# Moving five weight-residue splits of the first FFN pair from the Vector engine to GpSimd, and pulling the FFN norm's square-sum and root forward

A Trainium2 kernel in raw Bass, reviewed for correctness before it was run.

## The reference

~~~python
import math
import jax, jax.numpy as jnp
from jax import lax
import numpy as np
D_MODEL = 2048
BATCH = 1
SEQ = 512
DEPTH = 1
DEC_BATCH = 8
DEC_SEQ = 1
PAST_LEN = 1024
PAGE_SIZE = 128
MIX_WIDTH = D_MODEL
HEAD_DIM = 128
SB_HEADS = (MIX_WIDTH // 2) // HEAD_DIM
CM_DIM = 128
CM_HEADS = (MIX_WIDTH - SB_HEADS * HEAD_DIM) // CM_DIM
SB_W = SB_HEADS * HEAD_DIM
CM_W = CM_HEADS * CM_DIM
IN_W = 3 * SB_W + 2 * CM_W
CHUNK = 128
Q_BLOCK = 128
D_FF = ((8 * D_MODEL // 3 + 255) // 256) * 256
PLE_DIM = 256
EPS = 1e-6
SB_SCALE = 1.0 / math.sqrt(HEAD_DIM)
SB_BIAS_MIN = 2.0
SB_BIAS_MAX = 8.0
kernel_name = "hymba_stickbreak_chunkmlp_decode_step"
def rmsnorm(x, g):
    xf = x.astype(jnp.float32)
    y = xf * lax.rsqrt(jnp.mean(xf * xf, axis=-1, keepdims=True) + EPS)
    return (y * g.astype(jnp.float32)).astype(x.dtype)
def layernorm(x, g, b):
    xf = x.astype(jnp.float32)
    mu = jnp.mean(xf, axis=-1, keepdims=True)
    xc = xf - mu
    y = xc * lax.rsqrt(jnp.mean(xc * xc, axis=-1, keepdims=True) + EPS)
    return (y * g.astype(jnp.float32) + b.astype(jnp.float32)).astype(x.dtype)
def mixer_inputs(h, g_mix, w_in, g_q, g_k, sgu_ln_g, sgu_ln_b):
    B, L, _ = h.shape
    z = rmsnorm(h, g_mix) @ w_in
    q, k, v, u, vc = jnp.split(z, [SB_W, 2 * SB_W, 3 * SB_W, 3 * SB_W + CM_W], axis=-1)
    q = rmsnorm(q.reshape(B, L, SB_HEADS, HEAD_DIM), g_q)
    k = rmsnorm(k.reshape(B, L, SB_HEADS, HEAD_DIM), g_k)
    v = v.reshape(B, L, SB_HEADS, HEAD_DIM)
    u = jax.nn.gelu(u, approximate=False).reshape(B, L, CM_HEADS, CM_DIM)
    vc = jax.nn.gelu(vc, approximate=False).reshape(B, L, CM_HEADS, CM_DIM)
    vc = layernorm(vc, sgu_ln_g, sgu_ln_b)
    return q, k, v, u, vc
def stick_breaking(q, k, v, sb_bias, q_pos, k_pos):
    z = jnp.einsum('bqhd,bkhd->bhqk', q.astype(jnp.float32), k.astype(jnp.float32)) * SB_SCALE
    z = z + sb_bias.astype(jnp.float32)[None, :, None, None]
    causal = k_pos[None, :] < q_pos[:, None]
    log_keep = jnp.where(causal, jax.nn.log_sigmoid(-z), 0.0)
    after = lax.cumsum(log_keep, axis=3, reverse=True) - log_keep
    a = jnp.where(causal, jnp.exp(jax.nn.log_sigmoid(z) + after), 0.0)
    return jnp.einsum('bhqk,bkhd->bqhd', a, v.astype(jnp.float32)).astype(v.dtype)
def stick_breaking_prompt(q, k, v, sb_bias):
    B, L, H, D = q.shape
    nb = L // Q_BLOCK
    qb = q.reshape(B, nb, Q_BLOCK, H, D).transpose(1, 0, 2, 3, 4)
    pos = jnp.arange(L, dtype=jnp.int32)
    qpos_b = pos.reshape(nb, Q_BLOCK)
    out = lax.map(lambda args: stick_breaking(args[0], k, v, sb_bias, args[1], pos), (qb, qpos_b))
    return out.transpose(1, 0, 2, 3, 4).reshape(B, L, H, D)
def chunk_mlp(u, vn, w_s, b_s):
    B, L, H, D = vn.shape
    pad = (-L) % CHUNK
    vp = jnp.pad(vn, ((0, 0), (0, pad), (0, 0), (0, 0)))
    nc = (L + pad) // CHUNK
    vch = vp.reshape(B, nc, CHUNK, H, D)
    mask = jnp.tril(jnp.ones((CHUNK, CHUNK), dtype=bool))
    wm = jnp.where(mask[None], w_s, 0.0)
    mixed = jnp.einsum('hts,bcshd->bcthd', wm, vch) + b_s.T[:, :, None]
    mixed = mixed.reshape(B, nc * CHUNK, H, D)[:, :L]
    return (u * mixed).astype(u.dtype)
def layer_out(h, o_sb, o_cm, p, g_out_sb, g_out_cm, w_out, g_ffn, w_gate, w_up, w_down,
              g_ple, w_ple_gate, w_ple_proj):
    B, L, _ = h.shape
    o = jnp.concatenate([rmsnorm(o_sb.reshape(B, L, SB_W), g_out_sb),
                         rmsnorm(o_cm.reshape(B, L, CM_W), g_out_cm)], axis=-1)
    h = h + o @ w_out
    f = rmsnorm(h, g_ffn)
    h = h + (jax.nn.silu(f @ w_gate) * (f @ w_up)) @ w_down
    h = h + jax.nn.sigmoid(rmsnorm(h, g_ple) @ w_ple_gate) * (p @ w_ple_proj)
    return h
def setup_inputs(seed: int = 0) -> dict:
    key = jax.random.key(seed)
    ks = jax.random.split(key, 32)
    n_pages = PAST_LEN // PAGE_SIZE
    n_used = DEC_BATCH * n_pages
    n_phys = n_used + max(1, n_used // 4)
    def nrm(k, shape, s):
        return jax.random.normal(k, shape, jnp.float32) * s
    def gain(k, shape):
        return 1.0 + 0.1 * jax.random.normal(k, shape, jnp.float32)
    page_table = jax.random.permutation(ks[4], n_phys)[:n_used].reshape(DEC_BATCH, n_pages).astype(jnp.int32)
    sb_bias = (-jnp.linspace(SB_BIAS_MIN, SB_BIAS_MAX, SB_HEADS, dtype=jnp.float32)[None, :]
               + nrm(ks[25], (DEPTH, SB_HEADS), 0.1))
    return {
        "x_prompt": nrm(ks[0], (BATCH, SEQ, D_MODEL), 1.0),
        "x_sample": nrm(ks[1], (DEC_BATCH, DEC_SEQ, D_MODEL), 1.0),
        "cache_k": nrm(ks[2], (DEPTH, n_phys, PAGE_SIZE, SB_HEADS, HEAD_DIM), 1.0),
        "cache_v": nrm(ks[3], (DEPTH, n_phys, PAGE_SIZE, SB_HEADS, HEAD_DIM), 1.0),
        "page_table": page_table,
        "p_prompt": nrm(ks[5], (DEPTH, BATCH, SEQ, PLE_DIM), 1.0),
        "p_sample": nrm(ks[6], (DEPTH, DEC_BATCH, DEC_SEQ, PLE_DIM), 1.0),
        "g_mix": gain(ks[7], (DEPTH, D_MODEL)),
        "w_in": nrm(ks[8], (DEPTH, D_MODEL, IN_W), D_MODEL ** -0.5),
        "g_q": gain(ks[9], (DEPTH, HEAD_DIM)),
        "g_k": gain(ks[10], (DEPTH, HEAD_DIM)),
        "sb_bias": sb_bias,
        "sgu_ln_g": gain(ks[11], (DEPTH, CM_HEADS, CM_DIM)),
        "sgu_ln_b": nrm(ks[12], (DEPTH, CM_HEADS, CM_DIM), 0.02),
        "w_s": nrm(ks[13], (DEPTH, CM_HEADS, CHUNK, CHUNK), CHUNK ** -0.5),
        "b_s": gain(ks[14], (DEPTH, CM_HEADS, CHUNK)),
        "g_out_sb": gain(ks[15], (DEPTH, SB_W)),
        "g_out_cm": gain(ks[16], (DEPTH, CM_W)),
        "w_out": nrm(ks[17], (DEPTH, MIX_WIDTH, D_MODEL), MIX_WIDTH ** -0.5),
        "g_ffn": gain(ks[18], (DEPTH, D_MODEL)),
        "w_gate": nrm(ks[19], (DEPTH, D_MODEL, D_FF), D_MODEL ** -0.5),
        "w_up": nrm(ks[20], (DEPTH, D_MODEL, D_FF), D_MODEL ** -0.5),
        "w_down": nrm(ks[21], (DEPTH, D_FF, D_MODEL), D_FF ** -0.5),
        "g_ple": gain(ks[22], (DEPTH, D_MODEL)),
        "w_ple_gate": nrm(ks[23], (DEPTH, D_MODEL, D_MODEL), D_MODEL ** -0.5),
        "w_ple_proj": nrm(ks[24], (DEPTH, PLE_DIM, D_MODEL), PLE_DIM ** -0.5),
    }
def reference(x_prompt, x_sample, cache_k, cache_v, page_table, p_prompt, p_sample,
              g_mix, w_in, g_q, g_k, sb_bias, sgu_ln_g, sgu_ln_b, w_s, b_s, g_out_sb, g_out_cm,
              w_out, g_ffn, w_gate, w_up, w_down, g_ple, w_ple_gate, w_ple_proj):
    dec_b, dec_len = x_sample.shape[0], x_sample.shape[1]
    past_len = page_table.shape[1] * cache_k.shape[2]
    q_pos_s = past_len + jnp.arange(dec_len, dtype=jnp.int32)
    k_pos_s = jnp.arange(past_len + dec_len, dtype=jnp.int32)
    hp, hs = x_prompt, x_sample
    kp_l, vp_l, ks_l, vs_l, cs_l = [], [], [], [], []
    for i in range(DEPTH):
        qp, kp, vp, up, cp = mixer_inputs(hp, g_mix[i], w_in[i], g_q[i], g_k[i], sgu_ln_g[i], sgu_ln_b[i])
        o_sb_p = stick_breaking_prompt(qp, kp, vp, sb_bias[i])
        o_cm_p = chunk_mlp(up, cp, w_s[i], b_s[i])
        hp = layer_out(hp, o_sb_p, o_cm_p, p_prompt[i], g_out_sb[i], g_out_cm[i], w_out[i],
                       g_ffn[i], w_gate[i], w_up[i], w_down[i], g_ple[i], w_ple_gate[i], w_ple_proj[i])
        qs, kn, vn, us, cs = mixer_inputs(hs, g_mix[i], w_in[i], g_q[i], g_k[i], sgu_ln_g[i], sgu_ln_b[i])
        k_past = cache_k[i][page_table].reshape(dec_b, past_len, SB_HEADS, HEAD_DIM)
        v_past = cache_v[i][page_table].reshape(dec_b, past_len, SB_HEADS, HEAD_DIM)
        k_all = jnp.concatenate([k_past.astype(kn.dtype), kn], axis=1)
        v_all = jnp.concatenate([v_past.astype(vn.dtype), vn], axis=1)
        o_sb_s = stick_breaking(qs, k_all, v_all, sb_bias[i], q_pos_s, k_pos_s)
        o_cm_s = chunk_mlp(us, cs, w_s[i], b_s[i])
        hs = layer_out(hs, o_sb_s, o_cm_s, p_sample[i], g_out_sb[i], g_out_cm[i], w_out[i],
                       g_ffn[i], w_gate[i], w_up[i], w_down[i], g_ple[i], w_ple_gate[i], w_ple_proj[i])
        kp_l.append(kp)
        vp_l.append(vp)
        ks_l.append(kn)
        vs_l.append(vn)
        cs_l.append(cs)
    k_prompt_new = jnp.stack(kp_l)
    v_prompt_new = jnp.stack(vp_l)
    k_sample_new = jnp.stack(ks_l)
    v_sample_new = jnp.stack(vs_l)
    chunk_v_sample = jnp.stack(cs_l)
    return (hp, hs, k_prompt_new, v_prompt_new, k_sample_new, v_sample_new, chunk_v_sample)
_drawn_inputs = setup_inputs
def setup_inputs(seed=0):
    import zlib
    import numpy as np
    out = dict(_drawn_inputs(seed))
    spreads = {}
    factors = {'sgu_ln_b': 2.908, 'g_ple': 4.359}
    for name, (base, spread) in spreads.items():
        noise = np.random.default_rng([zlib.crc32(name.encode()), seed]).standard_normal(out[name].shape)
        drawn = base * np.exp(spread * noise) if base else spread * noise
        out[name] = __import__('jax').numpy.asarray(drawn.astype(out[name].dtype))
    for name, factor in factors.items():
        out[name] = (out[name] * factor).astype(out[name].dtype)
    return out
~~~

## The kernel before

This version passed the check below.

Parts that the change does not touch are left out, as marked.

~~~python
from collections import defaultdict, deque, namedtuple
from contextlib import ExitStack
import concourse.bass as bass
from concourse import mybir
F32 = mybir.dt.float32
F32R = mybir.dt.float32r
I32 = mybir.dt.int32
ALU = mybir.AluOpType
ACT = mybir.ActivationFunctionType
AXIS = mybir.AxisListType
P = 128
D_MODEL = 2048
PROMPT = 512
SAMPLES = 8
TOK = PROMPT + SAMPLES
HALF = TOK // 2
HEADS = 8
PAGES = 8
N_PHYS = 80
D_FF = 5632
EPS = 1e-6
SCALE = float(P) ** -0.5
KT = D_MODEL // P
SLOTS = 16
FFN_GROUP = 4
FFN_CHUNKS = D_FF // P // FFN_GROUP
U_MLP = HEADS
U_KV = U_MLP + 2 * HEADS
U_OUT = U_KV + 2 * HEADS
U_OUT_SB = U_OUT + 8
U_FFN = U_OUT_SB + 8
U_LOOP = U_FFN + 2 * FFN_GROUP
CHUNK_UNITS = 3 * FFN_GROUP
U_LAST_DOWN = U_LOOP + CHUNK_UNITS * (FFN_CHUNKS - 1)
U_PROJ = U_LAST_DOWN + FFN_GROUP
U_GATE = U_PROJ + 2
T_OUT = U_OUT
T_OUT_SB = T_OUT + KT
T_FFN = T_OUT_SB + KT
GROUPS = KT // 2
SUB = GROUPS * P // 2
SUBS = 6
RAW_SLOTS = 5
JOB0 = 2 * U_FFN
STAGES = 4
DOWN_STAGES = 6
DOWN_SLOT = (1, 2, 3, 5, 4, 0, 1, 2, 3, 5, 4, 0, 1, 2, 3, 5, 0, 1, 2, 3)
DOWN_ORDER = (0, 5, 1, 2, 3, 4, 6)
DOWN_COPIES = 5
PROJ_JOBS = 4
UNIT_JOBS = 7
DOWN_JOBS = 4 * UNIT_JOBS
CHUNK_COPIES = 4 * DOWN_COPIES
Pair = namedtuple("Pair", "n end jobs loads sums downs")
Down = namedtuple("Down", "n end jobs loads sums")
Plain = namedtuple("Plain", "end jobs loads")
Load = namedtuple("Load", "unit half slot turn after")
JOB_POS, JOB_SIZE, JOB_END, FREED, LOADS = [], [], [], [], []
HIGHS = defaultdict(list)
HOLDER = {}
FREE = deque([(0, "low", 0), (1, "low", 1), (2, "low", 2), (4, "out", U_OUT + 2 * KT), (3, "low", 3)])
def add_job(size, end):
    job = len(JOB_POS)
    pos = JOB_POS[-1] + JOB_SIZE[-1] if job else 0
    JOB_POS.append(pos)
    JOB_SIZE.append(size)
    JOB_END.append(end)
    for i in range(pos, pos + size):
        HOLDER[i] = job
    FREED.append(JOB_END[HOLDER[pos + size - 1 - SUBS]] if job >= PROJ_JOBS - 1 else 0)
# ... lines 71 to 118 left out
ITEMS, LAST_END = plan()
LAST_DOWN = add_plain(LAST_END, U_LAST_DOWN, FFN_GROUP, lambda k: 2 * k + 2)
GATE = add_plain(LAST_END + KT, U_GATE, KT, lambda k: k // 2 + 1)
ITEMS.append(LAST_DOWN)
UPS = 2 * FFN_CHUNKS
BUILT_UPS = UPS - 2
# ... lines 125 to 132 left out
X_PIECES = [0, 2, 4, 6, 8, 12, 16]
X_SQUARES = KT
FIRST_COLS = 2 * P
K_PER = (3, 2)
CONSTS = 11
RING = 2
CM_ROOT = U_OUT - 2
SB_ROOT = U_OUT + 7
SB_SPLITS = {U_OUT_SB - 2: range(0, 5), U_OUT_SB - 1: range(5, HEADS)}
K_PERIOD = 10
K_WIDE = K_PER[0] * (U_KV - K_PERIOD)
N_PAGES = SAMPLES * PAGES
K_MOST = 4
def k_period(j):
    return K_PERIOD + j // K_PER[0] if j < K_WIDE else U_KV + (j - K_WIDE) // K_PER[1]
LAST_K = [k_period(PAGES * b + PAGES - 1) for b in range(SAMPLES)]
SUM_END = [p + 1 + (p + 1) % 2 for p in LAST_K]
V_SLOTS = 3
O_SLOTS = 4
Page = namedtuple("Page", "by weigh add slot at early")
def v_plan():
    plan = []
    def tensor(u, at, slot):
        plan.append(Page("tensor", u, None, slot, at, False))
    def scalar(u, added, slot, early=False):
        plan.append(Page("scalar", u, added, slot, None, early))
    def vector(u, slot):
# ... lines 160 to 209 left out
V_PLAN = v_plan()
V_SUM = {21: (1, 14), 24: (2, 14), 29: (3, 14), 33: (4, 14), 36: (5, 14), 41: (6, 11), 45: (7, 14)}
V_UNITS = sorted({(page.weigh, j // PAGES) for j, page in enumerate(V_PLAN) if page.by == "tensor"} |
# ... lines 213 to 239 left out
DIAG = lambda kb: slice(kb * P, (kb + 1) * P)
OFF = {0: 512, 1: 1024, 2: 896}
CELLS = 1280
def k_pages(period):
    return [j for j in range(N_PAGES) if k_period(j) == period]
K_SLOT = [j % 3 if j < K_WIDE else j % 2 for j in range(N_PAGES)]
# ... lines 246 to 251 left out
def build(nc, w_units, x_t, p_t, cache_k, cache_v, page_table, g_mix, g_out, g_ffn, g_ple, g_q, g_k,
          ln_g, ln_b, w_s_t, b_s, sb_bias, w_s00, y_t, k_t, v_t, chunk_v_t):
    h_dram = nc.dram_tensor("h_dram", (P, KT, TOK), F32, kind="Internal").ap()
    proj_dram = nc.dram_tensor("proj_dram", (P, KT, TOK), F32, kind="Internal").ap()
    q_dram = nc.dram_tensor("q_dram", (P, HEADS, HALF), F32, kind="Internal").ap()
    q_rows_dram = nc.dram_tensor("q_rows_dram", (SAMPLES, HEADS * P), F32, kind="Internal").ap()
    with ExitStack() as ctx:
        def sb(name, shape, dt=F32, where=ctx):
            return where.enter_context(nc.sbuf_tensor(name, shape, dt))
        def sem(name):
            return ctx.enter_context(nc.semaphore(name))
# ... lines 263 to 297 left out
        H_KEYS, H_PAGES = 6, 12
# ... lines 299 to 363 left out
        out_ps = ctx.enter_context(nc.psum_tensor("out_ps", [P, 4, 512], F32))
        pair_ps = ctx.enter_context(nc.psum_tensor("pair_ps", [P, 2, 512], F32))
        tok_mix = ctx.enter_context(nc.psum_tensor("tok_mix", [P, 2, 512], F32))
# ... lines 367 to 412 left out
        DOWN_BANKS = (bank_x, bank_z, bank_v, bank_x, bank_z, bank_y, bank_v)
        DOWN_FRESH = (0, 1, 2, 5)
# ... lines 415 to 535 left out
        def _(sp):
# ... lines 537 to 620 left out
            def load(i):
                kind, value = LOADS[i].after
                if kind == "low":
                    sp.wait_ge(lo_done, JOB0 + value + 1)
                elif kind == "sum":
                    sp.wait_ge(w_summed, value)
# ... lines 627 to 671 left out
        def _(pool):
            steps = [0]
            def chained(ins):
                steps[0] += 1
                ins.then_inc(pool_step, 1)
                pool.wait_ge(pool_step, steps[0])
            pool.memset(ones[:, :], 1.0).then_inc(ones_built, 1)
            pool.wait_ge(ones_built, 1)
            chained(pool.memset(eps[:, :], EPS))
# ... lines 681 to 724 left out
            pool.wait_ge(x_lo_done, KT)
            pool.wait_ge(sq_done, X_SQUARES)
            for j in range(V_SLOTS):
                load_v(j)
# ... lines 729 to 741 left out
            chained(pool.tensor_tensor(y[:, 0, 0:n].rearrange("p (h s) -> p h s", s=SAMPLES), samples, samples, ALU.mult))
            while n > SAMPLES:
                n //= 2
                chained(pool.tensor_tensor(y[:, 0, 0:n], y[:, 0, 0:n], y[:, 0, n:2 * n], ALU.add))
            pool.tensor_tensor(sb_r[:, PROMPT:TOK], sb_r[:, PROMPT:TOK], y[:, 0, 0:n], ALU.add).then_inc(sb_sum_done, 1)
            def sum_squares(n, k, square):
                pool.wait_ge(sq_done, X_SQUARES + 3 * HEADS + n * KT + k + 1)
                if k:
                    ins = pool.tensor_tensor(h_sum[:, :], h_sum[:, :], square, ALU.add)
                else:
                    ins = pool.tensor_copy(h_sum[:, :], square)
                ins.then_inc(h_sum_done, 1)
                pool.wait_ge(h_sum_done, n * (KT - 1) + k + 1)
            for k in range(KT - 1):
                sum_squares(0, k, f[:, k, :])
            for n in range(KT):
                pool.wait_ge(proj_taken, n + 1)
                pool.dma_start(proj_dram[:, n, :], proj_stage[:, n % STAGES, :]).then_inc(proj_out[n % STAGES], 16)
            def residual(u, row, half):
                first = 4 * u + 2 * row
                return h_dram[:, first:first + 2, half * HALF:(half + 1) * HALF]
            for n in range(FFN_CHUNKS - 1):
                extra = ALU.add if n else ALU.bypass
                for u in range(4):
                    def send(i, dst, op=ALU.add):
                        k = DOWN_COPIES * u + i
                        pool.dma_start(dst, stage(k), accum_op=op).then_inc(h_added[DOWN_SLOT[k]], 16)
                    sums, copies = 8 * n + 2 * u, CHUNK_COPIES * n + DOWN_COPIES * u
                    pool.wait_ge(sums_staged, sums + 1)
                    send(0, residual(u, 0, 0))
                    pool.wait_ge(sums_staged, sums + 2)
                    send(1, residual(u, 1, 1))
                    pool.wait_ge(copies_staged, copies + 3)
                    send(2, q_dram[:, 2 * u:2 * u + 2, :], extra)
                    pool.wait_ge(copies_staged, copies + 4)
                    send(3, residual(u, 0, 1))
                    pool.wait_ge(copies_staged, copies + 5)
# ... lines 779 to 791 left out
        def _(act):
# ... lines 793 to 799 left out
            def high_w(u, j):
                cols = slice(j * 8 * P, (j + 1) * 8 * P)
                act.activation(w_hi[:, u % 2, cols], w_raw[:, u % 2, cols], ACT.Copy).then_inc(hi_done, 1)
            def split_w(u):
                act.wait_ge(w_in[u % 2], 16 * (u // 2 + 1))
# ... lines 805 to 810 left out
            def root(n, features, dst):
                act.wait_ge(x_sum_ready, n + 1)
                act.activation(halves(dst), pair, ACT.Sqrt, bias=eps[:, 0:1], scale=1.0 / features)\
                    .then_inc(root_done, 1)
            def load_ln_exp():
                act.preload_act_table_set("natural_log_exp_and_others")
# ... lines 817 to 822 left out
            def square_head(n, src):
                if n:
                    act.wait_ge(norm_done, n)
                act.activation(sq[:, :], src, ACT.Square).then_inc(sq_done, 1)
            def logits(i):
                act.wait_ge(z_ready, i + 1)
# ... lines 829 to 867 left out
            def sample_job(u):
# ... lines 869 to 871 left out
                return [(soft_s[:, :], z_s[:, :], soft_s_done)]
            def square_residual(k):
                act.wait_ge(h_final, k + 1)
                act.activation(f[:, k, :], h[:, k, :], ACT.Square).then_inc(sq_done, 1)
            def weigh_residual(k):
                if k == KT - 1:
                    act.wait_ge(x_sum_ready, 4)
                else:
                    act.wait_ge(h_sum_done, k + 1)
                act.activation(f[:, k, :], h[:, k, :], ACT.Copy, scale=gain_ffn[:, k:k + 1]).then_inc(f_done, 1)
            load_ln_exp()
            act.wait_ge(gain_in, 16)
            for k in range(KT):
# ... lines 885 to 891 left out
                if k == 1:
                    act.wait_ge(w_in_half, 16)
                    act.activation(w_hi[:, 0, FIRST_COLS:8 * P], w_raw[:, 0, FIRST_COLS:8 * P], ACT.Copy)\
                        .then_inc(hi_done, 1)
                if k == 5:
                    act.wait_ge(w_in[0], 16)
                    high_w(0, 1)
            split_w(1)
            for k in range(KT):
                act.activation(x_sq[:, k, :], h[:, k, :], ACT.Square).then_inc(sq_done, 1)
            split_w(2)
            act.wait_ge(built, 2)
            act.wait_ge(x_sum_ready, 1)
            act.activation(halves(x_r[:, :]), pair, ACT.Ln, bias=eps[:, 0:1], scale=1.0 / D_MODEL)\
                .then_inc(root_done, 1)
            act.wait_ge(root_done, 1)
            act.activation(x_r[:, :], x_r[:, :], ACT.Exp, scale=-0.5).then_inc(x_r_ready, 1)
            for u in range(1, U_FFN):
# ... lines 910 to 1006 left out
                if u in SB_SPLITS:
                    for k in SB_SPLITS[u]:
                        split(x_hi[:, k, :], q[:, k, :], gain_out[:, k:k + 1])
            def take_proj(n):
                act.wait_ge(ended, n + 1)
                if n >= STAGES:
# ... lines 1013 to 1019 left out
            def high(job, dst, src):
                act.wait_ge(ended, FREED[job])
                act.activation(dst, src, ACT.Copy).then_inc(hi_done, 1)
            def high_pair(item, k):
                job = item.jobs + k
# ... lines 1025 to 1052 left out
            def copy_part(n, acc):
                act.activation(part[:, n, :], acc, ACT.Copy).then_inc(copied, 1)
            def pair_of_tiles(item, acc, begun=False):
                x_acc, y_acc, z_acc = acc
                up, v = item.n % 2, item.n // 2
# ... lines 1058 to 1108 left out
                for k in range(DOWN_JOBS):
                    u, i = k // UNIT_JOBS, DOWN_ORDER[k % UNIT_JOBS]
                    after_end(item.end + k + 1)
                    if i not in (5, 2):
                        n = DOWN_COPIES * u + {0: 0, 1: 1, 3: 2, 4: 3, 6: 4}[i]
                        if n == DOWN_COPIES - 2:
                            act.wait_ge(joined, 3 * (4 * (item.n + 1) + 1))
                            act.wait_ge(silu_done, 2 * (item.n + 1) + 1)
                        if stage_uses(item.n, n):
                            act.wait_ge(h_added[DOWN_SLOT[n]], 16 * stage_uses(item.n, n))
                        act.activation(stage(n), DOWN_BANKS[i], ACT.Copy).then_inc(copies_staged, 1)
                    highs(item.end + k + 1)
            square_residual(KT - 2)
            act.wait_ge(w_in[(U_FFN + 1) % 2], 16 * ((U_FFN + 1) // 2 + 1))
            act.wait_ge(out_done, tiles_before(U_FFN) - 1)
            high_w(U_FFN + 1, 0)
            weigh_residual(KT - 4)
            weigh_residual(KT - 3)
            take_proj(0)
            square_residual(KT - 1)
            weigh_residual(KT - 2)
            take_proj(1)
            take_proj(2)
            act.wait_ge(x_sum_ready, 4)
            chained(act.activation(halves(h_r[:, :]), pair, ACT.Ln, bias=eps[:, 0:1], scale=1.0 / D_MODEL))
            act.activation(h_r[:, :], h_r[:, :], ACT.Exp, scale=-0.5).then_inc(root_done, 1)
            take_proj(3)
            high(3, slot(w_hi, 3), raw_slot(3))
            take_proj(4)
            high_op(0, 0, quad(0, 0, 0), 0)
            take_proj(5)
            high_op(0, 1, quad(0, 0, 1), 0)
            take_proj(6)
            take_proj(7)
            weigh_residual(KT - 1)
            first = ITEMS[0]
            high_pair(first, 0)
            take_proj(8)
            take_proj(9)
            take_proj(10)
            high_op(1, 0, quad(0, 0, 0), 4)
            take_proj(11)
            high_pair(first, 1)
            high_op(1, 1, quad(0, 0, 1), 4)
            for n in range(12, KT):
# ... lines 1154 to 1186 left out
            for j in range(2 * FFN_GROUP):
                for k in range(2 * j, 2 * j + 2):
# ... lines 1189 to 1193 left out
                    if k >= 2:
                        act.wait_ge(h_sum_done, KT + k - 2)
                    act.activation(h_sq[:, k % 2, :], h[:, k, :], ACT.Square).then_inc(sq_done, 1)
            load_ln_exp()
            act.wait_ge(x_sum_ready, 5)
            chained(act.activation(halves(h_r[:, :]), pair, ACT.Ln, bias=eps[:, 0:1], scale=1.0 / D_MODEL))
            act.activation(h_r[:, :], h_r[:, :], ACT.Exp, scale=-0.5).then_inc(root_done, 1)
            for m in range(KT):
                if m + 1 < KT:
# ... lines 1203 to 1207 left out
        def _(dve):
# ... lines 1209 to 1213 left out
            def low_w(u, j):
                dve.wait_ge(hi_done, 2 * u + j + 1)
                cols = slice(j * 8 * P, (j + 1) * 8 * P)
                dve.tensor_tensor(w_lo[:, u % 2, cols], w_raw[:, u % 2, cols], w_hi[:, u % 2, cols],
                                  ALU.subtract).then_inc(lo_done, 1)
            n_split = [0]
            def low_x(slot, src, gain):
                n_split[0] += 1
                dve.wait_ge(x_hi_done, n_split[0])
                dve.scalar_tensor_tensor(out=x_lo[:, slot, :], in0=src, scalar=gain, in1=x_hi[:, slot, :],
                                         op0=ALU.mult, op1=ALU.subtract).then_inc(x_lo_done, 1)
            def invert(n, dst):
                dve.wait_ge(root_done, n + 1)
                chained(dve.reciprocal(dst, dst), r_done)
            def normalise(n, dst, src, gain, done=norm_done):
# ... lines 1229 to 1467 left out
            def low(job, src):
                dve.wait_ge(hi_done, JOB0 + job + 1)
                dve.tensor_tensor(slot(w_lo, job), src, slot(w_hi, job), ALU.subtract).then_inc(lo_done, 1)
            def low_blocks(job, src):
                dve.wait_ge(hi_done, JOB0 + job + 1)
                dve.tensor_tensor(as_blocks(slot(w_lo, job)), src, as_blocks(slot(w_hi, job)), ALU.subtract)\
                    .then_inc(lo_done, 1)
            def after_low(job):
                dve.wait_ge(lo_done, JOB0 + job + 1)
            def add_weights(dst, x, w, op=ALU.add):
                dve.tensor_tensor(dst, x, w, op).then_inc(w_summed, 1)
            def low_pair(item, k):
                src = {0: raw(item.loads), 3: raw(item.loads + 3), 4: raw(item.loads + 1),
                       6: raw(item.loads + 2)}
# ... lines 1482 to 1491 left out
            def down_sums(item, u, n):
# ... lines 1493 to 1503 left out
                else:
                    after_low(item.jobs + UNIT_JOBS * u + 4)
                    add_weights(total, blocks_of(h0, 1), total, ALU.subtract)
            def begin(item, stage):
                if isinstance(item, Plain):
                    if stage:
# ... lines 1510 to 1545 left out
            def pair_of_tiles(item, after, acc, begun=False):
# ... lines 1547 to 1552 left out
                if building:
                    dve.wait_ge(act_hi_done, his + 1)
                    dve.tensor_tensor(b11[1][:, c, :], y11, b11[0][:, c, :], ALU.subtract).then_inc(act_lo_done, 1)
                    dve.wait_ge(act_lo_done, lows + 1)
                    dve.tensor_tensor(y11, y12, y11, ALU.subtract).then_inc(act_built, 1)
                    dve.wait_ge(act_built, built + 1)
                    dve.tensor_tensor(y12, y22, y12, ALU.subtract).then_inc(act_built, 1)
                    dve.wait_ge(act_hi_done, his + 2)
                    dve.tensor_tensor(b2[1][:, :, c, :], halves(yg[:, 1, :]), b2[0][:, :, c, :], ALU.subtract)\
                        .then_inc(act_lo_done, 1)
                if not begun:
                    low_pair(item, 3)
                    last_sum(item)
                    if building:
                        dve.wait_ge(act_hi_done, his + 3)
                        dve.tensor_tensor(t13[1][:, :, c, :], halves(yg[:, 0, :]), t13[0][:, :, c, :], ALU.subtract)\
                            .then_inc(act_lo_done, 1)
                        dve.wait_ge(act_lo_done, lows + 3)
                        dve.tensor_tensor(y11, y22, y11, ALU.subtract).then_inc(act_built, 1)
                        dve.wait_ge(act_built, built + 3)
                        dve.tensor_tensor(y21, y21, y11, ALU.subtract).then_inc(act_built, 1)
                    low_pair(item, 4)
                    if building:
                        dve.wait_ge(act_hi_done, his + 4)
                        dve.tensor_tensor(t24[1][:, :, c, :], yg[:, :, 0:HALF], t24[0][:, :, c, :], ALU.subtract)\
                            .then_inc(act_lo_done, 1)
                    low_pair(item, 5)
                begin(after, 0)
                if not begun:
                    low_pair(item, 6)
                dve.wait_ge(ended, item.end + 4)
                dve.wait_ge(copied, 4 * item.n + 1)
                join(part[:, 0, :], part[:, 0, :], y_acc)
                begin(after, 1)
                dve.wait_ge(copied, 4 * item.n + 4)
                join(part[:, 2, :], part[:, 2, :], part[:, 3, :])
                dve.wait_ge(ended, item.end + 6)
                join(part[:, 1, :], part[:, 1, :], z_acc)
                if up:
                    dve.wait_ge(silu_done, v + 1)
                    dve.wait_ge(joined, 3 * item.n + 3)
                    dve.tensor_tensor(halves(yg[:, 0, :]), halves(yg[:, 0, :]), part[:, 0:2, :], ALU.mult)
                begin(after, 2)
                if up:
                    dve.wait_ge(ended, item.end + 7)
                    dve.scalar_tensor_tensor(out=y21, in0=x_acc, scalar=-1.0, in1=y21,
                                             op0=ALU.mult, op1=ALU.mult).then_inc(up_read, 1)
                    dve.scalar_tensor_tensor(out=y22, in0=part[:, 2, :], scalar=-1.0, in1=y22,
                                             op0=ALU.mult, op1=ALU.mult).then_inc(up_done, 1)
                begin(after, 3)
                if up and v >= BUILT_UPS:
                    n = v % 2
                    dve.wait_ge(act_hi_done, 4 * BUILT_UPS + v - BUILT_UPS + 1)
                    dve.tensor_tensor(act_lo[:, 2 * n:2 * n + 2, :], yg[:, :, :], act_hi[:, 2 * n:2 * n + 2, :],
                                      ALU.subtract).then_inc(act_lo_done, 1)
            def add_outputs(item, u, n):
                k = DOWN_COPIES * u + n
                dve.wait_ge(copies_staged, CHUNK_COPIES * item.n + k + 1)
                dve.wait_ge(ended, item.end + UNIT_JOBS * u + 2 + 2 * n)
                dve.tensor_tensor(stage(k), stage(k), (bank_y, bank_v)[n], ALU.add).then_inc(sums_staged, 1)
            def down_weights(item, after):
# ... lines 1614 to 1653 left out
            add_weights(raw(first.loads + 1), raw(first.loads), raw(first.loads + 1))
            dve.wait_ge(root_done, 4)
            dve.wait_ge(f_done, KT - 1)
            for g in range(2):
# ... lines 1658 to 1660 left out
            low(3, raw_slot(3))
            for g in range(2):
                low_op(0, g, quad(0, 0, g))
            for g in range(2):
                combine_op(quad(0, 0, g), quad(0, 0, g), 1.0, quad(0, 1, g), 3 + g)
            low_pair(first, 0)
            dve.wait_ge(f_done, KT)
            for g in range(2):
                scale_op(1, 1, g)
            for g in range(2):
                low_op(1, g, quad(0, 0, g))
            for g in range(2):
                combine_op(quad(0, 0, g), quad(0, 0, g), -1.0, quad(1, 1, g), 7 + g)
            low_pair(first, 1)
            after_low(first.jobs + 1)
            add_weights(w_sum[:, :], w_sum[:, :], raw(first.loads))
            for g in range(2):
                low_op(2, g, quad(0, 0, g))
            begin(first, 3)
            for g in range(2):
                scale_op(1, 0, g)
            for g in range(2):
                combine_op(quad(0, 1, g), quad(1, 1, g), 1.0, quad(0, 1, g), 7 + g)
            low_pair(first, 3)
            last_sum(first)
            for g in range(2):
                low_op(3, g, quad(1, 0, g))
            for g in range(2):
                combine_op(quad(1, 0, g), quad(0, 0, g), -1.0, quad(1, 0, g), 11 + g)
            for g in range(2):
                low_op(4, g, quad(0, 1, g))
            low_pair(first, 4)
            for g in range(2):
                low_op(5, g, quad(1, 1, g))
            low_pair(first, 5)
            for g in range(2):
                low_op(6, g, quad(1, 0, g))
            low_pair(first, 6)
            for item, after in zip(ITEMS, ITEMS[1:]):
                if isinstance(item, Down):
                    down_weights(item, after)
                else:
                    pair_of_tiles(item, after, up_acc if item.n % 2 else gate_acc, begun=item.n == 0)
            def low_next(end):
                for item, k in HIGHS[end]:
                    low(item.jobs + k, raw(item.loads + k))
            for j in range(2 * FFN_GROUP):
                for k in range(2 * j, 2 * j + 2):
                    if k % 4 == 0:
                        dve.wait_ge(h_back[k // 4], 16)
                    dve.wait_ge(ended, LAST_DOWN.end + k + 1)
                    dve.tensor_tensor(halves(h[:, k, :]), halves(h[:, k, :]), last_ps(k), ALU.add).then_inc(taken, 1)
                    if k:
                        low_x(k - 1, h[:, k - 1, :], gain_ple[:, k - 1:k])
                low_next(LAST_DOWN.end + 2 * j + 2)
            low_x(KT - 1, h[:, KT - 1, :], gain_ple[:, KT - 1:KT])
            dve.wait_ge(root_done, 5)
            for m in range(KT):
                if m % HEADS == 0:
# ... lines 1720 to 1728 left out
        def _(pe):
            def block_products(u, blk, t, hi, lo, first, last):
# ... lines 1731 to 1737 left out
                if last:
                    mm.then_inc(out_done, 1)
            def unit(u, tiles, operand, each=None, between={}):
                per = SLOTS // tiles
                for b in range(SLOTS):
                    if u == 0 and b == 0:
                        pe.wait_ge(first_lo_done, 1)
                    elif b % 8 == 0 or u == 0 and b == FIRST_COLS // P:
                        pe.wait_ge(lo_done, 2 * u + b // 8 + 1)
                    if b in between:
                        between[b]()
# ... lines 1749 to 1761 left out
            def sum_features(x, ready, done, reader):
                pe.wait_ge(ready, done)
                wait_free(pair_free, reader)
                for a in range(2):
                    mm = pe.matmul(pair_ps[:, a, 0:HALF], ones[:, :], x[:, a * HALF:(a + 1) * HALF],
                                   start=True, stop=True)
                return mm
            def sum_head(n):
                sum_features(sq, sq_done, X_SQUARES + n + 1, (ln_done, n + 1)).then_inc(ms_ready, 1)
            def turn(src, u, ready, done):
                pe.wait_ge(ready, done)
                pe.wait_ge(tok_read, reads_before("turn", u))
                for c in range(4):
                    mm = pe.transpose(tok_ps[:, c * P:(c + 1) * P], src[:, c * P:(c + 1) * P], ident[:, :])
                mm.then_inc(turned, 1)
            def mix(i):
                pe.wait_ge(built, 2)
                pe.wait_ge(tok_read, reads_before("turn", U_MLP + 2 + 2 * i) + 1)
                wait_free(mix_free, (mix_read, i + 1))
                for c in range(4):
                    mm = pe.matmul(mix_ps[:, c * P:(c + 1) * P], v_tok[:, c, :], w_mix[:, i, :],
                                   start=True, stop=True)
                mm.then_inc(mixed, 1)
            def scores(i):
                pe.wait_ge(norm_done, 2 * HEADS + i + 1)
                wait_free(pair_free, (z_done, i + 1))
                wait_free(mix_free, (z_done, i + 1))
                for kb in range(4):
# ... lines 1790 to 1792 left out
                for kb in range(3):
# ... lines 1794 to 1796 left out
                    mm = pe.matmul(dst, key, q[:, i, PROMPT - n:PROMPT], start=True, stop=True)
                mm.then_inc(z_ready, 1)
            def sum_later(i):
                pe.wait_ge(keep_done, i + 1)
                wait_free(pair_free, (pair_read, i + 2))
                wait_free(mix_free, (arg_done, i + 1))
                pe.matmul(pair_flat[:, 0:512], later[:, :], keep[:, 0:512], start=True, stop=True)
# ... lines 1804 to 1815 left out
            def attend(i, u):
# ... lines 1817 to 1821 left out
                for kb in range(3):
                    n = (3 - kb) * P
                    mm = pe.matmul(tok_ps[:, PROMPT - n:PROMPT], v_tok[:, kb, :], z[:, OFF[kb]:OFF[kb] + n],
                                   start=False, stop=kb == 2, skip_group_check=True)
                mm.then_inc(av_ready, 1)
            def wait_sums(u):
                earlier = [x for x, _ in V_UNITS if x <= u - 2]
# ... lines 1829 to 1864 left out
            for u in range(1, U_FFN):
# ... lines 1866 to 1883 left out
                elif u <= U_OUT:
                    between[8] = lambda u=u: turn(y[:, 1, :], u, out_read, u)
                    if u == CM_ROOT:
                        between[10] = lambda: sum_features(cm_r, cm_sum_done, 1, (root_done, 2))\
                            .then_inc(x_sum_ready, 1)
                elif u == U_OUT + 2:
                    between[10] = lambda: attend(HEADS - 1, U_OUT + 1)
                elif u == SB_ROOT:
                    between[2] = lambda: sum_features(sb_r, sb_sum_done, 2, (root_done, 3))\
                        .then_inc(x_sum_ready, 1)
                for j in v_pages(u):
                    between[V_PLAN[j].at] = lambda j=j, u=u: weigh_values(j, u)
# ... lines 1896 to 1909 left out
                elif u == U_MLP:
                    pe.wait_ge(norm_done, HEADS)
                    wait_free(pair_free, (pair_read, 1))
                    for hd in range(HEADS):
                        mm = pe.transpose(pair_flat[0:SAMPLES, hd * P:(hd + 1) * P], q[:, hd, PROMPT:TOK],
                                          ident[:, :])
                    mm.then_inc(q_rows_ready, 1)
                elif U_MLP < u < U_KV and u % 2 == 1:
                    sum_head(HEADS + (u - U_MLP - 1) // 2)
# ... lines 1919 to 1922 left out
                elif u == U_OUT + 1:
                    sum_later(HEADS - 1)
            def after_low(job):
                pe.wait_ge(lo_done, JOB0 + job + 1)
            def plain_block(job, b, tile, hi, lo, first, last):
                cols = slice(b * P, (b + 1) * P)
# ... lines 1929 to 1933 left out
                if last:
                    mm.then_inc(ended, 1)
            def product(item, k, acc, fresh):
                job = item.jobs + k
                after_low(job)
                hi, lo = ops[k]
                for g in range(GROUPS):
# ... lines 1941 to 1944 left out
                    for n, (w, x) in enumerate(((w_h, hi), (w_h, lo), (w_l, hi))):
                        mm = pe.matmul(acc, w, x[:, g, :], start=fresh and g == 0 and n == 0,
                                       stop=g == GROUPS - 1 and n == 2, skip_group_check=True)
                mm.then_inc(ended, 1)
            def pair_of_tiles(item, acc):
                x_acc, y_acc, z_acc = acc
# ... lines 1951 to 1978 left out
            def down_tiles(item):
                pair0 = 4 * (item.n + 1)
                pe.wait_ge(act_lo_done, lows_of_up(2 * (item.n + 1)))
                for k in range(DOWN_JOBS):
# ... lines 1983 to 1997 left out
                        pe.wait_ge(copies_staged, copies)
                    elif i == 3:
                        pe.wait_ge(copies_staged, copies + 1)
                    elif i == 4:
                        pe.wait_ge(copies_staged, copies + 2)
                    elif i == 6:
                        pe.wait_ge(sums_staged, sums + 2)
                    after_low(job)
                    fresh = i in DOWN_FRESH
                    for a in range(2):
                        for c in range(2):
                            cols = slice((2 * a + c) * P, (2 * a + c + 1) * P)
                            w_h, w_l = slot(w_hi, job)[:, cols], slot(w_lo, job)[:, cols]
                            hi, lo = down_operand(i, 0, c), down_operand(i, 1, c)
                            for n, (w, x) in enumerate(((w_h, hi), (w_h, lo), (w_l, hi))):
                                mm = pe.matmul(DOWN_BANKS[i][:, a, :], w, x, start=fresh and c == 0 and n == 0,
                                               stop=c == 1 and n == 2, skip_group_check=True)
                    mm.then_inc(ended, 1)
            pe.wait_ge(p_lo_done, 2)
            for n in range(KT):
                job = n // 4
                if n % 4 == 0:
                    after_low(job)
                if n < 2:
                    pe.wait_ge(out_read, T_FFN - 1 + n)
                else:
                    pe.wait_ge(proj_taken, n - 1)
                for k in range(2):
                    plain_block(job, n % 4 * 2 + k, tile_ps(n), p_hi[:, k, :], p_lo[:, k, :], k == 0, k == 1)
                if n == 1:
                    pe.wait_ge(h_sum_done, KT - 1)
                    pe.wait_ge(sq_done, X_SQUARES + 3 * HEADS + KT)
                    wait_free(pair_free, (root_done, 4))
                    for a in range(2):
                        half = slice(a * HALF, (a + 1) * HALF)
                        pe.matmul(pair_ps[:, a, 0:HALF], ones[:, :], h_sum[:, half], start=True, stop=False)
                        mm = pe.matmul(pair_ps[:, a, 0:HALF], ones[:, :], f[:, KT - 1, half], start=False, stop=True)
                    mm.then_inc(x_sum_ready, 1)
            pe.wait_ge(root_done, 4)
            pe.wait_ge(tok_read, len(tok_jobs))
            for item in ITEMS[:-1]:
                if isinstance(item, Down):
                    down_tiles(item)
                else:
                    if item.n == 1:
                        pe.wait_ge(proj_taken, KT)
                    pair_of_tiles(item, up_acc if item.n % 2 else gate_acc)
            def last_down(t, k):
                plain_block(LAST_DOWN.jobs + t // 2, t % 2 * FFN_GROUP + k, last_ps(t), act_hi[:, k, :], act_lo[:, k, :],
                            k == 0, k == FFN_GROUP - 1)
            pe.wait_ge(act_lo_done, lows_of_up(UPS - 1))
            pe.wait_ge(gate_read, 2 * FFN_CHUNKS)
            pe.wait_ge(joined, 3 * (4 * FFN_CHUNKS - 1))
            for t in range(3):
                if t == 2:
                    pe.wait_ge(joined, 3 * 4 * FFN_CHUNKS)
# ... lines 2054 to 2067 left out
            for m in range(KT):
                pe.wait_ge(taken, KT + m - 1)
                for b in range(SLOTS):
# ... lines 2071 to 2077 left out
                    if m == 0 and b == 12:
                        sum_features(h_sum, h_sum_done, 2 * KT - 1, (root_done, 5)).then_inc(x_sum_ready, 1)
def kernel(x_prompt, x_sample, cache_k, cache_v, page_table, p_prompt, p_sample, g_mix, w_in, g_q, g_k,
           sb_bias, sgu_ln_g, sgu_ln_b, w_s, b_s, g_out_sb, g_out_cm, w_out, g_ffn, w_gate, w_up, w_down,
# ... lines 2082 to 2134 left out
    aps = {k: nc.dram_tensor(k, v.shape, mybir.dt.from_np(v.dtype), kind="ExternalInput").ap()
           for k, v in arrays.items()}
    aps |= {k: nc.dram_tensor(k, s, F32, kind="ExternalOutput").ap() for k, s in outs.items()}
# ... lines 2138 to 2149 left out
~~~

## The change

The start of the FFN is limited by the Vector engine, which builds the activation operands and also the low halves of the first pair's weights. The change gives weight jobs 2 to 6 of that pair to GpSimd, which is free once it has issued the projection stores; `lo_done` keeps the order of jobs across the two engines. It also squares the last residual tile before `take_proj(0)`, slips the PE square-sum between the two blocks of projection 1, and computes `h_r` before `take_proj(1)`, so that everything behind `root_done` 4 starts sooner.

~~~diff
--- before.py
+++ after.py
@@ -48,8 +48,9 @@
 DOWN_ORDER = (0, 5, 1, 2, 3, 4, 6)
 DOWN_COPIES = 5
 PROJ_JOBS = 4
 UNIT_JOBS = 7
+POOL_LOWS = 2
 DOWN_JOBS = 4 * UNIT_JOBS
 CHUNK_COPIES = 4 * DOWN_COPIES
 Pair = namedtuple("Pair", "n end jobs loads sums downs")
 Down = namedtuple("Down", "n end jobs loads sums")
@@ -756,8 +757,16 @@
                 sum_squares(0, k, f[:, k, :])
             for n in range(KT):
                 pool.wait_ge(proj_taken, n + 1)
                 pool.dma_start(proj_dram[:, n, :], proj_stage[:, n % STAGES, :]).then_inc(proj_out[n % STAGES], 16)
+            first = ITEMS[0]
+            sources = {3: raw(first.loads + 3), 4: raw(first.loads + 1), 6: raw(first.loads + 2)}
+            for k in range(POOL_LOWS, UNIT_JOBS):
+                job = first.jobs + k
+                pool.wait_ge(lo_done, JOB0 + job)
+                pool.wait_ge(hi_done, JOB0 + job + 1)
+                pool.tensor_tensor(slot(w_lo, job), sources[k] if k in sources else w_sum[:, :], slot(w_hi, job),
+                                   ALU.subtract).then_inc(lo_done, 1)
             def residual(u, row, half):
                 first = 4 * u + 2 * row
                 return h_dram[:, first:first + 2, half * HALF:(half + 1) * HALF]
             for n in range(FFN_CHUNKS - 1):
@@ -1123,16 +1132,16 @@
             act.wait_ge(out_done, tiles_before(U_FFN) - 1)
             high_w(U_FFN + 1, 0)
             weigh_residual(KT - 4)
             weigh_residual(KT - 3)
+            square_residual(KT - 1)
             take_proj(0)
-            square_residual(KT - 1)
             weigh_residual(KT - 2)
-            take_proj(1)
-            take_proj(2)
             act.wait_ge(x_sum_ready, 4)
             chained(act.activation(halves(h_r[:, :]), pair, ACT.Ln, bias=eps[:, 0:1], scale=1.0 / D_MODEL))
             act.activation(h_r[:, :], h_r[:, :], ACT.Exp, scale=-0.5).then_inc(root_done, 1)
+            take_proj(1)
+            take_proj(2)
             take_proj(3)
             high(3, slot(w_hi, 3), raw_slot(3))
             take_proj(4)
             high_op(0, 0, quad(0, 0, 0), 0)
@@ -1582,8 +1591,10 @@
                     low_pair(item, 6)
                 dve.wait_ge(ended, item.end + 4)
                 dve.wait_ge(copied, 4 * item.n + 1)
                 join(part[:, 0, :], part[:, 0, :], y_acc)
+                if begun:
+                    after_low(item.jobs + UNIT_JOBS - 1)
                 begin(after, 1)
                 dve.wait_ge(copied, 4 * item.n + 4)
                 join(part[:, 2, :], part[:, 2, :], part[:, 3, :])
                 dve.wait_ge(ended, item.end + 6)
@@ -1675,28 +1686,23 @@
             after_low(first.jobs + 1)
             add_weights(w_sum[:, :], w_sum[:, :], raw(first.loads))
             for g in range(2):
                 low_op(2, g, quad(0, 0, g))
-            begin(first, 3)
             for g in range(2):
                 scale_op(1, 0, g)
             for g in range(2):
                 combine_op(quad(0, 1, g), quad(1, 1, g), 1.0, quad(0, 1, g), 7 + g)
-            low_pair(first, 3)
             last_sum(first)
             for g in range(2):
                 low_op(3, g, quad(1, 0, g))
             for g in range(2):
                 combine_op(quad(1, 0, g), quad(0, 0, g), -1.0, quad(1, 0, g), 11 + g)
             for g in range(2):
                 low_op(4, g, quad(0, 1, g))
-            low_pair(first, 4)
             for g in range(2):
                 low_op(5, g, quad(1, 1, g))
-            low_pair(first, 5)
             for g in range(2):
                 low_op(6, g, quad(1, 0, g))
-            low_pair(first, 6)
             for item, after in zip(ITEMS, ITEMS[1:]):
                 if isinstance(item, Down):
                     down_weights(item, after)
                 else:
@@ -2012,8 +2018,19 @@
                             for n, (w, x) in enumerate(((w_h, hi), (w_h, lo), (w_l, hi))):
                                 mm = pe.matmul(DOWN_BANKS[i][:, a, :], w, x, start=fresh and c == 0 and n == 0,
                                                stop=c == 1 and n == 2, skip_group_check=True)
                     mm.then_inc(ended, 1)
+            def sum_residual():
+                pe.wait_ge(h_sum_done, KT - 1)
+                wait_free(pair_free, (root_done, 4))
+                for a in range(2):
+                    pe.matmul(pair_ps[:, a, 0:HALF], ones[:, :], h_sum[:, a * HALF:(a + 1) * HALF],
+                              start=True, stop=False)
+                pe.wait_ge(sq_done, X_SQUARES + 3 * HEADS + KT)
+                for a in range(2):
+                    mm = pe.matmul(pair_ps[:, a, 0:HALF], ones[:, :], f[:, KT - 1, a * HALF:(a + 1) * HALF],
+                                   start=False, stop=True)
+                mm.then_inc(x_sum_ready, 1)
             pe.wait_ge(p_lo_done, 2)
             for n in range(KT):
                 job = n // 4
                 if n % 4 == 0:
@@ -2023,17 +2040,10 @@
                 else:
                     pe.wait_ge(proj_taken, n - 1)
                 for k in range(2):
                     plain_block(job, n % 4 * 2 + k, tile_ps(n), p_hi[:, k, :], p_lo[:, k, :], k == 0, k == 1)
-                if n == 1:
-                    pe.wait_ge(h_sum_done, KT - 1)
-                    pe.wait_ge(sq_done, X_SQUARES + 3 * HEADS + KT)
-                    wait_free(pair_free, (root_done, 4))
-                    for a in range(2):
-                        half = slice(a * HALF, (a + 1) * HALF)
-                        pe.matmul(pair_ps[:, a, 0:HALF], ones[:, :], h_sum[:, half], start=True, stop=False)
-                        mm = pe.matmul(pair_ps[:, a, 0:HALF], ones[:, :], f[:, KT - 1, half], start=False, stop=True)
-                    mm.then_inc(x_sum_ready, 1)
+                    if n == 1 and k == 0:
+                        sum_residual()
             pe.wait_ge(root_done, 4)
             pe.wait_ge(tok_read, len(tok_jobs))
             for item in ITEMS[:-1]:
                 if isinstance(item, Down):
~~~

## The check

The check is the build for the chip, then a run in the instruction-level simulator with its race detector on. The run must end, and the outputs must be finite and agree with the reference within bounds. The ways it can end:

A. it passes
B. a data race: two accesses to the same memory (SBUF, PSUM or DRAM) that nothing orders, a PSUM bank conflict among them
C. a semaphore race: a wait that different increments can meet, or an increment or clear that is not ordered with a wait and can change what the wait sees
D. deadlock or hang: instructions wait on each other for ever, whether the build finds the cycle, the simulator stops, or the run times out
E. NaN or inf turns up in an output or on the way
F. wrong values: finite, but they differ from the reference by more than the check allows
G. a read of memory that was never written or still holds another tile's data, or an access out of bounds
H. the build refuses the kernel: no space, an operand or instruction that the hardware rules do not allow, or a check of the builder such as low-precision accumulation
I. the chip stops the program with an error

## The review, before the run

**`lo_done`, now raised by two engines.** The Vector engine raises it for jobs `first.jobs` and `first.jobs + 1`. GpSimd starts job k only after `pool.wait_ge(lo_done, JOB0 + job)`, so its five increments follow in order. The Vector engine's next low belongs to `after`, and `after_low(item.jobs + UNIT_JOBS - 1)` now stands before `begin(after, 1)`. In the general path `begin(after, 0)` precedes `low_pair(item, 6)`, so it cannot hold a low itself. Increments are totally ordered and every count keeps its meaning. Safe.

**`w_lo` slots and sources.** `high` waits for `ended` at `FREED[job]`, and GpSimd waits for `hi_done`, so reuse of a `w_lo` slot is covered. Sources 3, 4 and 6 match `low_pair`; jobs 2 and 5 read `w_sum`. ScalarE's high must already wait for the matching `w_summed`, so `hi_done` carries that order to GpSimd.

**`w_sum`.** `last_sum` overwrites S2, which low 2 reads on GpSimd. The Down path uses `after_low(... + 4)`, the low that reads S2, before its own subtraction. The hidden `last_sum` most likely waits for job 2 in the same way, and that wait still works across engines.

**Deadlock.** GpSimd reaches its lows after `proj_taken` 16. Job 2's high needs projection 16 finished (two 512-column pieces per job, six pieces: job 6 reuses job 3's). The Vector scaling and combining needed for operands 2 to 4 precedes `last_sum`, so no cycle appears. On ScalarE, `square_residual(KT - 1)` precedes the `x_sum_ready` wait, and `take_proj(0)` needs only `ended` 1. PE reaches `sum_residual` without needing `take_proj(1)`.

**PSUM.** `sum_residual` opens one group in each of the two banks of `pair_ps`, then closes both. The Trainium skill's PSUM page says a starting matmul clears flags only in its own bank, so the open `tile_ps(1)` group is untouched. `wait_free` keeps its place among the `pair_ps` users.

**`f` and `h_sum`.** `weigh_residual(KT - 2)` waits for `h_sum_done` KT-1, and `weigh_residual(KT - 1)` for `x_sum_ready` 4. Safe.

**Raw weight slots: the least trusted place.** From the operands, job 3 is A12·B21, so `raw(first.loads + 3)` is A12. S4, built by `last_sum`, also needs A12. That raw slot therefore has three readers: ScalarE's high 3, low 3 and `last_sum`.

The old Vector order was `low_pair(first, 3)` then `last_sum(first)`. Low 3 waited for high 3, so finishing `last_sum` implied all three reads were over. A reload keyed on `sp.wait_ge(w_summed, value)` was then correct, and that is the natural release for this slot.

Now low 3 is on GpSimd, and `last_sum` follows only low 2. High 3 (job 7) waits for job 4's pieces, hence for the end of PE product 0. Low 3 waits for high 3. Neither precedes `last_sum`. SP can see the fourth sum, start the next pair's DMA into this slot, and overwrite A12 while ScalarE or GpSimd has yet to read it.

The times are close. Low 2 and the sum take a few microseconds after projection 16; product 0, with 24 matmuls, takes about as long before high 3 can start. The new `after_low` before `begin(after, 1)` holds the Vector engine, not SP, and comes too late.

This is safe only if the hidden plan releases the slot on a later low, or if `last_sum` waits for job 3. The Down counterpart's minimal wait argues against the latter. The other slots fare better: `loads` is done with after the S2 sum, which follows low 1; `loads + 1` and `loads + 2` end with lows 4 and 6, whose counts are still right.

**Numerics and legality.** The subtraction is the same. GpSimd touches only SBUF, and sharing ports with the Vector engine costs time only. Its output dtype for the matmul operand is a small build risk.

Chances: A 36, B 50, C 3, D 3, E 1, F 3, G 1, H 3, I 0.

Forecast: B.

## The result

The version failed with a data race.

~~~text
RaceCondition: Single-core race (core 0)
WRITE(w_fifth) without proper synchronization with prior op READ(w_fifth) which is Pool instruction #148, but this WRITE is only synchronized with Pool instructions through #147. The current op is SDMA packets on HWDGE queue of SP (qSPDynamicHW) engines 0,1,2,3,4,5,6,7,8,9,10,11,12,13,14,15 (#193 on engine 0).
Prior Instruction I-3030 :  PL TensorTensor wait:S[hi_done]>=120 out=[dt.float32r@w_lo_set+1024:[[4096, 128], [1, 1024]]] in=[dt.float32@w_fifth_set:[[1024, 128], [1, 1024]], dt.float32r@w_hi_set+1024:[[4096, 128], [1, 1024]]] op=AluOpType.subtract  update:S[lo_done]++1
Current Instruction I-1249 :  SP DMACopy wait:S[w_summed]>=4 out=[dt.float32@w_fifth_set:[[1024, 128], [1, 1024]]] in=[dt.float32@w_units_set+15467520:[[2048, 128], [1, 1024]]] queue=qSPDynamicHW mode=Copy oob_is_err=True cce_op=AluOpType.bypass single_packet=False ant_dge_precooked=True  update:S[f_in4]+=16
~~~

## The repair

A later version passed the same check. Against the failing version:

~~~diff
--- before.py
+++ after.py
@@ -43,19 +43,19 @@
 RAW_SLOTS = 5
 JOB0 = 2 * U_FFN
 STAGES = 4
 DOWN_STAGES = 6
 DOWN_SLOT = (1, 2, 3, 5, 4, 0, 1, 2, 3, 5, 4, 0, 1, 2, 3, 5, 0, 1, 2, 3)
 DOWN_ORDER = (0, 5, 1, 2, 3, 4, 6)
 DOWN_COPIES = 5
 PROJ_JOBS = 4
 UNIT_JOBS = 7
-POOL_LOWS = 2
+POOL_LOWS = 4
 DOWN_JOBS = 4 * UNIT_JOBS
 CHUNK_COPIES = 4 * DOWN_COPIES
 Pair = namedtuple("Pair", "n end jobs loads sums downs")
 Down = namedtuple("Down", "n end jobs loads sums")
 Plain = namedtuple("Plain", "end jobs loads")
 Load = namedtuple("Load", "unit half slot turn after")
 JOB_POS, JOB_SIZE, JOB_END, FREED, LOADS = [], [], [], [], []
 HIGHS = defaultdict(list)
 HOLDER = {}
@@ -753,19 +753,19 @@
                     ins = pool.tensor_copy(h_sum[:, :], square)
                 ins.then_inc(h_sum_done, 1)
                 pool.wait_ge(h_sum_done, n * (KT - 1) + k + 1)
             for k in range(KT - 1):
                 sum_squares(0, k, f[:, k, :])
             for n in range(KT):
                 pool.wait_ge(proj_taken, n + 1)
                 pool.dma_start(proj_dram[:, n, :], proj_stage[:, n % STAGES, :]).then_inc(proj_out[n % STAGES], 16)
             first = ITEMS[0]
-            sources = {3: raw(first.loads + 3), 4: raw(first.loads + 1), 6: raw(first.loads + 2)}
+            sources = {4: raw(first.loads + 1), 6: raw(first.loads + 2)}
             for k in range(POOL_LOWS, UNIT_JOBS):
                 job = first.jobs + k
                 pool.wait_ge(lo_done, JOB0 + job)
                 pool.wait_ge(hi_done, JOB0 + job + 1)
                 pool.tensor_tensor(slot(w_lo, job), sources[k] if k in sources else w_sum[:, :], slot(w_hi, job),
                                    ALU.subtract).then_inc(lo_done, 1)
             def residual(u, row, half):
                 first = 4 * u + 2 * row
                 return h_dram[:, first:first + 2, half * HALF:(half + 1) * HALF]
@@ -1681,22 +1681,24 @@
             for g in range(2):
                 low_op(1, g, quad(0, 0, g))
             for g in range(2):
                 combine_op(quad(0, 0, g), quad(0, 0, g), -1.0, quad(1, 1, g), 7 + g)
             low_pair(first, 1)
             after_low(first.jobs + 1)
             add_weights(w_sum[:, :], w_sum[:, :], raw(first.loads))
             for g in range(2):
                 low_op(2, g, quad(0, 0, g))
+            begin(first, 3)
             for g in range(2):
                 scale_op(1, 0, g)
             for g in range(2):
                 combine_op(quad(0, 1, g), quad(1, 1, g), 1.0, quad(0, 1, g), 7 + g)
+            low_pair(first, 3)
             last_sum(first)
             for g in range(2):
                 low_op(3, g, quad(1, 0, g))
             for g in range(2):
                 combine_op(quad(1, 0, g), quad(0, 0, g), -1.0, quad(1, 0, g), 11 + g)
             for g in range(2):
                 low_op(4, g, quad(0, 1, g))
             for g in range(2):
                 low_op(5, g, quad(1, 1, g))
~~~

## Which parts matter

Each of these was run through the same check:

- the repair without its part at lines 762 to 762 (from `sources = {3: raw(first.loads + 3), 4: raw(first.loads + 1), 6: raw(fi`) of the failing version: passed the check
- only the part of the repair at lines 52 to 52 (from `POOL_LOWS = 2`) of the failing version: deadlocked ("DeadlockException: Deadlock detected! / simulate(): machine quiescent with 6 timeline(s) still parked — deadlock: /   core 0 I-10018: parked on SemWait { wait: SyncWait { sync_type: semaphore, id: 183, ant_name: Some("lo_done"), wait_mode: sem_ge_imm, wait_value: Some(119), wait_reg: None }, receive_overhead_ns: 11 }")
- only the part of the repair at lines 762 to 762 (from `sources = {3: raw(first.loads + 3), 4: raw(first.loads + 1), 6: raw(fi`) of the failing version: failed with a data race ("RaceCondition: Single-core race (core 0) / WRITE(w_sum) without proper synchronization with prior op READ(w_sum) which is Pool instruction #148, but this WRITE is only synchronized with Pool instructions through #147. / Prior Instruction I-3030 :  PL TensorTensor wait:S[hi_done]>=120 out=[dt.float32r@w_lo_set+1024:[[4096, 128], [1, 1024]]] in=[dt.float32@w_sum_set:[[1024, 128], [1, 1024]], dt.float32r@w_hi_set+1024:[[4096, 128], [1, 1024]]] op=AluOpType.subtract  update:S[lo_done]++1")
- only the part of the repair at lines 1690 to 1690 (from `for g in range(2):`) of the failing version: failed with a data race ("RaceCondition: Single-core race (core 0) / WRITE(w_lo) without proper synchronization with prior op WRITE(w_lo) which is DVE instruction #717, but this WRITE is only synchronized with DVE instructions through #714. / Prior Instruction I-10018 : DVE TensorTensor wait:S[hi_done]>=119 out=[dt.float32r@w_lo_set:[[4096, 128], [1, 1024]]] in=[dt.float32@w_sum_set:[[1024, 128], [1, 1024]], dt.float32r@w_hi_set:[[4096, 128], [1, 1024]]] op=AluOpType.subtract  update:S[lo_done]++1")
- only the part of the repair at lines 1694 to 1694 (from `last_sum(first)`) of the failing version: failed with a semaphore race ("SemaphoreRace: Pool (I-3029) waits for semaphore $183 lo_done >= 119, which can be met by Pool (I-3027) (incremented it to 119) and also by DVE (I-10024) (incremented it to 120): on hardware the wait may pass after either.")
- the repair without its part at lines 52 to 52 (from `POOL_LOWS = 2`) of the failing version: failed with a data race ("RaceCondition: Single-core race (core 0) / WRITE(w_lo) without proper synchronization with prior op WRITE(w_lo) which is DVE instruction #717, but this WRITE is only synchronized with DVE instructions through #714. / Prior Instruction I-10018 : DVE TensorTensor wait:S[hi_done]>=119 out=[dt.float32r@w_lo_set:[[4096, 128], [1, 1024]]] in=[dt.float32@w_sum_set:[[1024, 128], [1, 1024]], dt.float32r@w_hi_set:[[4096, 128], [1, 1024]]] op=AluOpType.subtract  update:S[lo_done]++1")

## Why

**The read that lost its order.** The change gives GpSimd the low halves for k = 2 to 6 of the first pair through `for k in range(POOL_LOWS, UNIT_JOBS):` with `POOL_LOWS = 2`. For k = 3 the source is `raw(first.loads + 3)`. The same change deletes `low_pair(first, 3)` from the Vector engine, where it stood directly before `last_sum(first)`.

**Which instruction it is.** `U_FFN` works out to 56, so `JOB0` is 112. GpSimd's wait `JOB0 + job + 1` equals 120 for job 7. With `first.jobs` at 4, after the four projection jobs, that is k = 3. The tool's I-3030 waits for `hi_done` 120, reads `w_fifth` and writes `w_lo` at +1024. It is that subtraction.

**How the message comes about.** The SP load in the message waits for `w_summed` 4, which matches `sp.wait_ge(w_summed, value)`. The body of `last_sum` is left out, but it fits as the fourth sum.

Before the change, low 3 came ahead of `last_sum` in Vector program order, so the fourth sum implied that `w_fifth` had been read. After it, of GpSimd's lows `last_sum` is ordered behind low 2 alone. The message fits this: the write is synchronized with Pool "only" through #147, while the reader is #148. Nothing makes SP wait for low 3, so the next DMA into `w_fifth` may land before it.

The run that changed only line 762 supports this. There k = 3 reads `w_sum`, and the race moves to `w_sum`, again through #147 against #148.

**What the repair does.** Three parts act together.
- `POOL_LOWS = 4` takes k = 2 and 3 away from GpSimd.
- `begin(first, 3)` returns low 2 to the Vector engine. A partial run shows this: I-10018 there is a DVE subtraction from `w_sum` waiting for `hi_done` 119, which is job 6.
- `low_pair(first, 3)` returns low 3 ahead of `last_sum`.

`w_summed` 4 then again follows the read of `w_fifth`. This restores a real order; it does not merely silence the checker.

**What the runs of parts decide.** Line 762 is inert: the repair without it passed, because a loop starting at 4 never looks up key 3.

Line 52 is needed: without it, both engines do lows 2 and 3, and `w_lo` races.

Line 52 alone deadlocks. In Vector order, low 1 raises `lo_done` to 118. The instruction named, whose engine the message does not give but which is probably in `last_sum`, parks at 119, because no engine does low 2 any more. GpSimd's first low, job 8, needs 120, so it cannot supply the missing count.

Line 1694 alone leaves two engines doing job 7 and becomes a semaphore race on `lo_done`. Line 1690 alone races on `w_lo`.

**Not settled.** Line 52 with only one of 1690 and 1694 was not run. By the counts, leaving out either low keeps `lo_done` below the 120 GpSimd needs. Another possible cure would leave the lows on GpSimd and put `after_low(first.jobs + 3)` before `last_sum(first)`; not run. Whether ScalarE's high 3 was also unordered against the load is not shown, since the message names only the Pool reader.

## On a chip

Yes, it could do harm: the DMA may replace `w_fifth` before GpSimd subtracts, which would give finite but wrong low halves for job 7. This rests on the code and the message, which show no semaphore that orders the two, and on the Trainium skill's architecture page, which says engines run in parallel and synchronise only through semaphores; no chip run is shown.

## The review in hindsight

The forecast was right, and so was the cause. The deciding step was to list every reader of one raw slot and ask what the reload's semaphore still implied: "Now low 3 is on GpSimd, and `last_sum` follows only low 2." From that it concluded that "SP can see the fourth sum, start the next pair's DMA into this slot". The tool reported this pair of accesses, down to `w_summed` 4.

It could not see `plan()` or `last_sum`, and it marked both assumptions: that the slot's release is keyed on the sum, and that `last_sum` waits for job 2 only. The run bears out the first, and "through #147" fits the second. Its ring arithmetic also holds: job 7 shares the `w_lo` place of job 4, and the tool shows +1024. It judged the other raw slots safe, and the passing repair, which keeps lows 4 to 6 on GpSimd, agrees.

It also listed ScalarE's high 3 as a reader that may be overtaken; the message confirms only GpSimd's.

## What to carry to other kernels

When an instruction moves to another engine, list the buffers it reads and find which semaphore releases each one for its next writer. A release raised by a later instruction of the old engine may have covered the read by program order alone, and that cover goes when the read leaves. Having the moved work raise its own semaphore in the right order, as `lo_done` did here, says nothing about other semaphores such as `w_summed`. Move a counted job whole as well: a job done by no engine ended in a deadlock here, and a job done by two engines in a race.
